# A change to a kernel

A Trainium2 kernel in raw Bass. Each change is traced through the code before it is run; then its result is given, and at the end why.

## The inputs

From the reference program:

~~~python
D_MODEL = 1024
BATCH = 1
SEQ = 128
DEPTH = 2
DEC_BATCH = 1
DEC_SEQ = 256
PAST_LEN = 128
GRID_W = 64
N_MIXERS = 2
EPS = 1e-6
N_MOD = 9
D_FF = 2816
FFN_RES = 0.5
D_RNN = 1280
RG_BLOCKS = 10
RG_BLOCK = D_RNN // RG_BLOCKS
CONV_W = 4
CONV_PAD_L = (CONV_W - 1) // 2
RG_C = 8.0
GLA_HEADS = 4
GLA_QK = D_MODEL // 2
GLA_V = D_MODEL
GLA_DK = GLA_QK // GLA_HEADS
GLA_DV = GLA_V // GLA_HEADS
GLA_RANK = 16
GLA_TAU = 16.0
GLA_CHUNK = 32
GLA_IN = 2 * GLA_QK + 2 * GLA_V + 2 * GLA_RANK
kernel_name = "hybrid_rglru_gla_diffusion_step"
~~~

The reference program's inputs, by name, type and shape:

~~~text
x_prompt: float32 [1, 128, 1024]
x_sample: float32 [1, 256, 1024]
c: float32 [1, 1024]
state_rglru: float32 [1, 1, 2, 1280]
state_gla: float32 [1, 1, 2, 4, 128, 256]
c_ctx: float32 [1024]
ada_w: float32 [2, 1024, 9216]
ada_b: float32 [2, 9216]
norm_g: float32 [2, 3, 1024]
ffn_w_in: float32 [2, 2, 1024, 5632]
ffn_w_out: float32 [2, 2, 2816, 1024]
rg_w_in: float32 [1, 1024, 2560]
rg_conv_w: float32 [1, 4, 1280]
rg_conv_b: float32 [1, 1280]
rg_w_a: float32 [1, 2, 10, 128, 128]
rg_b_a: float32 [1, 2, 1280]
rg_w_i: float32 [1, 2, 10, 128, 128]
rg_b_i: float32 [1, 2, 1280]
rg_lambda: float32 [1, 2, 1280]
rg_w_out: float32 [1, 1280, 1024]
gla_w_in: float32 [1, 1024, 3104]
gla_w_g2: float32 [1, 2, 16, 512]
gla_b_g: float32 [1, 2, 512]
gla_norm: float32 [1, 1024]
gla_w_out: float32 [1, 1024, 1024]
final_norm: float32 [1024]
~~~

## The kernel

This version passes the check below. Parts that the changes do not touch are left out, as marked.

~~~python
from contextlib import ExitStack
import numpy as np
import concourse.bass as bass
from concourse import mybir
F32 = mybir.dt.float32
F32R = mybir.dt.float32r
U8 = mybir.dt.uint8
ACT = mybir.ActivationFunctionType
ALU = mybir.AluOpType
P = 128
D = 1024
DC = D // P
TP, TS = 128, 256
T = TP + TS
# ... lines 15 to 24 left out
HEADS = 4
DV = 256
RANK = 16
TAU = 16.0
QSCALE = float(P) ** -0.5
NT = T // P
LEVELS = [64, 32, 16, 8, 4, 2, 1]
NLEV = len(LEVELS)
# ... lines 33 to 38 left out
X_BANK = [0, 1, 2, 3, 0, 1, 0, 1, 0, 1]
# ... lines 40 to 47 left out
RING = 4
KH = FC // 2
WMAX = KH * P
# ... lines 51 to 56 left out
BASE, WIDTH, COUNT = {}, [], {}
for _name, _n, _w in PHASES:
    assert _n % RING == 0
    BASE[_name], COUNT[_name] = len(WIDTH), _n
# ... lines 61 to 81 left out
def build(nc, d):
    ctx = ExitStack()
    def sb(name, shape, dt=F32, scope=None):
        return (scope or ctx).enter_context(nc.sbuf_tensor(name, shape, dt))
    def sem(name):
        return ctx.enter_context(nc.semaphore(name))
    with ctx:
        x = sb("x", [P, DC, T])
        raw = sb("raw", [P, RING, WMAX])
        w_hi_sb = sb("w_hi_sb", [P, RING, WMAX], F32R)
        w_lo_sb = sb("w_lo_sb", [P, RING, WMAX], F32R)
# ... lines 93 to 96 left out
        mod = mod_all[:, :, :].rearrange("p (l j) c -> p l j c", l=2)
# ... lines 98 to 100 left out
        ones = sb("ones", [P, P])
        eps = sb("eps", [P, 1])
# ... lines 103 to 106 left out
        spare = sb("spare", [P, 8])
        scr = sb("scr", [P, 4, T])
        ss, sq, sq_last = (scr[:, j, :] for j in range(3))
        diag = scr[:, 3, :].rearrange("p (a b) -> p a b", a=NT)
        rstd = sb("rstd", [P, HEADS * NT])
        hbuf_scope = ExitStack()
        h_hi = sb("h_hi", [P, DC, T], F32R, hbuf_scope)
        h_lo = sb("h_lo", [P, DC, T], F32R, hbuf_scope)
# ... lines 115 to 132 left out
        rgy_scope.close()
        gla_scope = ExitStack()
        qk = sb("qk", [P, HEADS, 2, T], F32, gla_scope)
        vt = sb("vt", [P, NT, HEADS * DV], F32, gla_scope)
        sr = sb("sr", [P, DC, T], F32, gla_scope)
        bcum = sb("bcum", [P, HEADS, 2, T], F32, gla_scope)
        ebuf = sb("ebuf", [P, 2, 2, T], F32, gla_scope)
        scores = sb("scores", [P, T], F32, gla_scope)
        qfb = sb("qfb", [P, 2, TS], F32, gla_scope)
        kbar = sb("kbar", [P, 4, P], F32, gla_scope)
# ... lines 143 to 148 stand in the diff
        out_scope.close()
        mask_in = y_out[:, :, :].rearrange("p m t -> p (m t)")[:, 0:NLEV * P]
        sb("span_all", [P, 2 * DC * T + 2 * FC * T], F32, ctx)
        extra = sb("extra", [P, 2 * D], F32, ctx)
# ... lines 153 to 156 left out
        pst = extra[:, 0:2 * DV].rearrange("p (a b) -> p a b", a=2)
        mst = extra[:, 2 * DV:4 * DV].rearrange("p (a b) -> p a b", a=2)
        at = 4 * DV
        bl = extra[:, at:at + 4 * HEADS].rearrange("p (h j) -> p h j", h=HEADS)
        ebl = extra[:, at + 4 * HEADS:at + 6 * HEADS].rearrange("p (h j) -> p h j", h=HEADS)
# ... lines 162 to 168 left out
        bank = [ctx.enter_context(nc.psum_tensor(f"bank{i}", [P, 512], F32)) for i in range(4)]
        wide = ctx.enter_context(nc.psum_tensor("wide", [P, 1024], F32))
        bank += [wide[:, 0:512], wide[:, 512:1024]]
        bank += [ctx.enter_context(nc.psum_tensor(f"bank{i}", [P, 512], F32)) for i in (6, 7)]
# ... lines 173 to 187 left out
        gla_g = sm("gla_g")
        wz = small[:, SMALL["wz"][0]:SMALL["wz"][0] + WZ]
        ident = sm("ident")
# ... lines 191 to 196 left out
        s0_loaded = sem("s0_loaded")
# ... lines 198 to 200 left out
        w_split = sem("w_split")
        w_used = sem("w_used")
        drained = sem("drained")
# ... lines 204 to 257 left out
        zz_drained = sem("zz_drained")
        b_ready = sem("b_ready")
        v_copied = sem("v_copied")
        d_ready = sem("d_ready")
        e_ready = sem("e_ready")
        qkt_ready = sem("qkt_ready")
        s_done = sem("s_done")
        s_drained = sem("s_drained")
        bl_ready = sem("bl_ready")
        ei_ready = sem("ei_ready")
# ... lines 268 to 274 stand in the diff
        u_done = sem("u_done")
        u_copied = sem("u_copied")
        st_ready = sem("st_ready")
        o_done = sem("o_done")
# ... lines 279 to 288 stand in the diff
        og_ready = sem("og_ready")
        class Seq:
            def __init__(self, eng, s):
# ... lines 292 to 299 left out
            def step(self, ins):
                self.mark(ins)
                self.wait()
# ... lines 303 to 311 left out
            if q == 4 and n == TS:
                return ap.rearrange("p (r w) -> p r w", r=ROWS)
            return ap
# ... lines 315 to 324 stand in the diff
            def load_block(src, i, b):
                s = b % RING
                sp.dma_start(raw[:, s, 0:src.shape[2]],
                             src[bass.ds(RING * i + b, 1)].rearrange("a p k -> p (a k)")).then_inc(w_loaded[s], 16)
            def phase(name, src):
                base = BASE[name]
                start = 0 if base else 1
                with sp.Fori(start, COUNT[name] // RING) as i:
                    for b in range(RING):
                        sp.wait_ge(w_split, RING * i + (base + b - RING + 1))
                        load_block(src, i, b)
            sp.dma_start(small[:, :], d["small"]).then_inc(small_loaded, 16)
            sp.dma_start(extra[:, :], d["c_row"].to_broadcast([P, 2 * D])).then_inc(crow_loaded, 16)
# ... lines 338 to 373 left out
        def _(pool):
            seq = Seq(pool, pool_seq)
# ... lines 376 to 391 left out
            def low_y(m):
                pool.wait_ge(rg_yhi, m + 1)
                nc.gpsimd.tensor_tensor(y_lo[:, m, :], y32[:, m, :], y_hi[:, m, :].bitcast(F32),
                                        ALU.subtract).then_inc(rg_yready, 1)
            n_ada = ADA_START
            for f in (0, 1, 2):
# ... lines 398 to 402 left out
                if f == 0:
                    for m in range(RC):
                        pool.wait_ge(rg_scanned, 2 * m + 2)
                        s = s_slot[m % len(s_slot)]
                        nc.gpsimd.tensor_copy(rg_state[:, 0, m:m + 1], s[:, 0, TP - 1:TP])
                        nc.gpsimd.tensor_copy(rg_state[:, 1, m:m + 1], s[:, 1, 0:1]).then_inc(rg_kept, 1)
                        if m >= 2:
# ... lines 410 to 434 stand in the diff
                    nc.gpsimd.tensor_tensor(eq[:, :, 1, :], f[:, :, 1, :], ref_f, ALU.subtract)
# ... lines 436 to 443 stand in the diff
                for j, k in enumerate(ks):
                    w = slice((at + j) * P, (at + j + 1) * P)
                    pe.matmul(out, w_hi_sb[:, slot, w], hi[k], start=start and j == 0, stop=False)
                    pe.matmul(out, w_hi_sb[:, slot, w], lo[k], start=False, stop=False)
                    last = pe.matmul(out, w_lo_sb[:, slot, w], hi[k], start=False,
                                     stop=stop and j == len(ks) - 1)
                return last
            h_chunks = ([h_hi[:, k, :] for k in range(DC)], [h_lo[:, k, :] for k in range(DC)])
# ... lines 452 to 498 left out
            def one_tile_blocks(name, chunks, ks, hi_ready, ready, n0, early=5, together=RING):
                base, n = BASE[name], COUNT[name]
                if base:
                    pe.wait_ge(drained, base)
                arriving(base, ks, chunks, hi_ready, ready, n0, early, bank, together)
                with pe.Fori(1, n // RING) as i:
                    for b in range(RING):
                        pe.wait_ge(drained, RING * i + (base + b - RING + 1))
                        pe.wait_ge(w_split, RING * i + (base + b + 1))
                        tile(bank[b][:, 0:T], b, ks, *chunks, True, True).then_inc(w_used, 1)
# ... lines 509 to 581 left out
            pe.wait_ge(drained, base)
# ... lines 583 to 589 left out
            for b in range(RING, DC):
                pe.wait_ge(drained, base + b - RING + 1)
                pe.wait_ge(w_split, base + b + 1)
                tile(bank[b % RING][:, 0:T], b % RING, range(DC), *h_chunks, True, True).then_inc(w_used, 1)
# ... lines 594 to 596 left out
                for u in ZZ_AT[b - RING]:
                    hd, dr = u // 2, u % 2
                    if u >= 4:
# ... lines 600 to 630 stand in the diff
                    pe.wait_ge(s_drained, n - 1)
                else:
# ... lines 633 to 639 stand in the diff
                    tok = slice(t * P, (t + 1) * P)
                    last = pe.matmul(bank[4 + n % 2][:, tok], e[:, 1, tok], e[:, 0, tok], start=True, stop=True)
                last.then_inc(s_done, 1)
            def turn_keys(hd):
# ... lines 644 to 649 stand in the diff
            def chunk_states(hd):
# ... lines 651 to 656 stand in the diff
                last.then_inc(u_done, 1)
            def outputs(hd):
                pe.wait_ge(st_ready, hd + 1)
                pe.wait_ge(q_ready, hd + 1)
                pe.wait_ge(s_drained, (hd + 1) * (NLEV + 1))
                if hd:
                    pe.wait_ge(o_copied, hd)
                for c in range(2):
                    vc = slice(hd * DV + c * P, hd * DV + (c + 1) * P)
                    cs = slice(c * P, (c + 1) * P)
                    for t in range(NT):
                        tok = slice(t * P, (t + 1) * P)
                        out = bank[6 + c][:, tok]
                        last = pe.matmul(out, vt[:, t, vc], score_buf[hd % 3][:, tok], start=True, stop=t == 0)
                        if t:
                            stok = slice((t - 1) * P, t * P)
                            sf = s0[:, hd, 0, cs] if t == 1 else mst[:, 0, cs]
                            sbk = s0[:, hd, 1, cs] if t == 2 else mst[:, 1, cs]
                            pe.matmul(out, sf, qfb[:, 0, stok], start=False, stop=False)
# ... lines 676 to 717 stand in the diff
        def _(act):
            A = nc.scalar.activation
            seq = Seq(act, act_seq)
            def hi_of(n, i=None, per=0):
# ... lines 722 to 724 left out
                if i is not None or n >= RING:
                    act.wait_ge(w_used, off * RING + (n - RING + 1))
                w = WIDTH[n]
                A(w_hi_sb[:, s, 0:w], raw[:, s, 0:w], ACT.Copy).then_inc(w_hi, 1)
            def ahead(n):
                if n + RING < BLOCKS:
                    hi_of(n + RING)
            def norm_stats(q):
                if q == 0:
                    for m in range(DC - 1):
                        square(0, m)
                        if m == 4:
                            act.wait_ge(masks_loaded, 16)
                            A(masks[:, :, :], mask_in.rearrange("p (a b) -> p a b", a=NLEV),
                              ACT.Copy).then_inc(masks_made, 1)
# ... lines 740 to 750 left out
            def norm_apply(q, tables):
                nc.scalar.preload_act_table_set(tables)
                layer, j = layer_of(q)
# ... lines 754 to 788 left out
            def square(q, m):
# ... lines 790 to 793 left out
                if m == 0:
                    if q:
                        act.wait_ge(sum_done, q)
                    A(ss[:, :], x[:, m, :], ACT.Square).then_inc(sq_made, 1)
                    return
                act.wait_ge(sq_added, (DC - 2) * q + m - 1)
                A(sq[:, :], x[:, m, :], ACT.Square).then_inc(sq_made, 1)
# ... lines 801 to 805 left out
            def copy_states(hd):
                act.wait_ge(u_done, hd + 1)
                if hd:
                    act.wait_ge(state_out, 16 * (hd + 1))
                A(pst[:, :, :], bank[3][:, :].rearrange("p (a b) -> p a b", a=2), ACT.Copy).then_inc(u_copied, 1)
                act.wait_ge(u_copied, hd + 1)
                act.dma_start(d["gla_state"][hd], pst[:, :, :]).then_inc(state_out, 16)
# ... lines 813 to 820 stand in the diff
            A(crow, crow, ACT.Silu).then_inc(crow_ready, 1)
            norm_stats(0)
            act.wait_ge(masks_made, 1)
            norm_apply(0, "silu_and_others")
            A(wz_hi[:, :], wz, ACT.Copy).then_inc(csil_ready, 1)
            ffn_in(0)
            A(rgc[:, 5, :], lam, ACT.Abs).then_inc(act_seq, 1)
            seq.n += 1
            seq.wait()
            A(rgc[:, 6, :], rgc[:, 5, :], ACT.Exp, scale=-1.0).then_inc(rgc_ready, 1)
# ... lines 831 to 836 left out
            def centre_tap(m):
                act.wait_ge(w_used, base + RG_AT["x", m] + 1)
                if m >= 4:
                    act.wait_ge(rg_p, m - 3)
                A(xc[:, m % 4, :], bank[X_BANK[m]][:, 0:T], ACT.Identity, bias=conv_b[:, m:m + 1],
                  scale=conv_w[:, m, 1:2]).then_inc(tap_ready, 1)
# ... lines 843 to 849 left out
            def gates(m):
# ... lines 851 to 853 left out
                for dr in range(2):
                    act.wait_ge(gate_done, GATES_BEFORE[m] + dr + 1)
                    A(bank[6 + dr][:, 0:T], bank[6 + dr][:, 0:T], ACT.Tanh, bias=rgc[:, 0, col[dr]],
                      scale=0.5).then_inc(tanh_a, 1)
                for dr in range(2):
# ... lines 859 to 862 left out
                    A(bank[4 + dr][:, 0:T], bank[4 + dr][:, 0:T], ACT.Tanh, bias=rgc[:, 1, col[dr]],
                      scale=0.5).then_inc(tanh_i, 1)
# ... lines 865 to 868 left out
                    A(a[:, dr, :], bank[6 + dr][:, 0:T], ACT.Exp, bias=rgc[:, 2, col[dr]],
                      scale=rgc[:, 2, col[dr]]).then_inc(gate_read, 1)
# ... lines 871 to 998 left out
            A(zT, bank[4][0:2 * RANK, 0:T], ACT.Copy).then_inc(z_copied, 1)
            for b in range(RING, DC):
                n = BASE["gla_qk"] + b
                act.wait_ge(w_used, n + 1)
                act.wait_ge(drained, n)
                A(qk[:, b // 2, b % 2, :], bank[b % RING][:, 0:T], ACT.Copy,
                  scale=1.0 if b % 2 else QSCALE).then_inc(drained, 1)
                ahead(n)
                for u0 in ZZ_AT[b - RING][::2]:
                    made = seq.value()
                    for u in (u0, u0 + 1):
# ... lines 1010 to 1012 left out
                        seq.mark(A(zz_tmp[u % 4], bank[4 + u % 4][:, 0:T], ACT.Abs,
                                   bias=gla_b[:, u % 2, u // 2:u // 2 + 1]))
                    for u in (u0, u0 + 1):
                        act.wait_ge(act_seq, made + 1 + u % 2)
                        seq.mark(A(zz_tmp[u % 4], zz_tmp[u % 4], ACT.Exp, scale=-1.0))
# ... lines 1018 to 1075 stand in the diff
            only_weights("ffn_out3", 6, 2)
            norm_stats(6)
        @block.vector
        def _(dve):
            V = nc.vector
            seq = Seq(dve, dve_seq)
            def lo_of(n, i=None):
# ... lines 1083 to 1086 left out
                V.tensor_tensor(w_lo_sb[:, s, 0:w], raw[:, s, 0:w], w_hi_sb[:, s, 0:w].bitcast(F32),
                                ALU.subtract).then_inc(w_split, 1)
            def ahead(n):
                if n + RING < BLOCKS:
                    lo_of(n + RING)
            def take_mods(j0, j1, n, src=None):
                dve.wait_ge(ada_used, n)
                bias = ada_b[:, j0:j1].rearrange("p (j a) -> p j a", a=1).to_broadcast([P, j1 - j0, 2])
# ... lines 1095 to 1112 left out
            def make_gain(q):
                layer, j = layer_of(q)
# ... lines 1115 to 1117 left out
            def make_halfgate(f):
                layer, j = f // 2, 2 * (f % 2)
# ... lines 1120 to 1224 left out
            def update_x(m, q, bk, scale_of):
                for t0, n, g in GROUPS:
                    last = V.scalar_tensor_tensor(row_major(x[:, m, t0:t0 + n], q, n),
                                                  col_major(bank[bk][:, t0:t0 + n], q, n), scale_of(m, g),
                                                  row_major(x[:, m, t0:t0 + n], q, n), ALU.mult, ALU.add)
                last.then_inc(x_ready, 1)
            def ffn_out(f, ada=None):
                base = BASE[f"ffn_out{f}"]
                for b in range(2 * DC):
# ... lines 1234 to 1237 left out
                    if b % 2:
                        m = b // 2
                        dve.wait_ge(w_used, base + b + 1)
                        update_x(m, None, m % 2, lambda m, g: halfgate[:, f, m, g:g + 1])
                        n_x[0] += 1
                        dve.wait_ge(x_ready, n_x[0])
                        V.sem_inc(drained, 2)
                    if 0 < b < 2 * DC - 1:
# ... lines 1246 to 1256 stand in the diff
                    if b < DC - 1:
                        ahead(base + b)
                    if 0 < b < DC - 1:
                        add_square(norm_q, b)
            def rg_constants():
                dve.wait_ge(rgc_ready, 1)
                V.tensor_scalar(rgc[:, 7, :], rgc[:, 6, :], 1.0, None, ALU.add).then_inc(rgc_ready, 1)
                dve.wait_ge(csil_ready, 2)
                seq.step(V.tensor_tensor(wz_lo[:, :], wz, wz_hi[:, :].bitcast(F32), ALU.subtract))
# ... lines 1266 to 1275 left out
                V.tensor_scalar(rgc[:, 0:2, :], sm("gate_b").rearrange("p (a b) -> p a b", a=2), 0.5, None,
                                ALU.mult).then_inc(rgc_ready, 1)
# ... lines 1278 to 1365 left out
            def outputs(m):
                dve.wait_ge(rg_sum, m + 1)
                dve.wait_ge(gelu_ready, m + 1)
                V.tensor_tensor(y32[:, m, :], a_slot[m % 4][:, 0, :], gate[:, m, :], ALU.mult).then_inc(rg_yc, 1)
# ... lines 1370 to 1488 left out
            outputs(6)
# ... lines 1490 to 1492 left out
            both_ways(8)
            outputs(7)
            both_ways(9)
# ... lines 1496 to 1502 stand in the diff
                take_mods(n_ada, n_ada + ADA_IN[f], n_ada + ADA_IN[f])
                n_ada += ADA_IN[f]
                make_gain(f + 2)
# ... lines 1506 to 1511 left out
            def take_qk(b):
                dve.wait_ge(w_used, BASE["gla_qk"] + b + 1)
                V.tensor_scalar(qk[:, b // 2, b % 2, :], bank[b % RING][:, 0:T], 1.0 if b % 2 else QSCALE, None,
                                ALU.mult).then_inc(drained, 1)
# ... lines 1516 to 1541 left out
            last.then_inc(bl_ready, 1)
            dve.wait_ge(masks_made, 1)
            def merge(n):
                hd, l = divmod(n, NLEV + 1)
                buf = score_buf[hd % 3]
                dve.wait_ge(s_done, n + 1)
                ps = bank[4 + n % 2][:, 0:T]
                if l == 0:
                    if hd == 3:
                        dve.wait_ge(o_done, 1)
                    V.tensor_scalar(buf, ps, 2.0, None, ALU.mult).then_inc(s_drained, 1)
                else:
                    dve.wait_ge(s_drained, n)
                    mask = masks[:, l - 1:l, :].to_broadcast([P, NT, P])
                    V.copy_predicated(buf.rearrange("p (a b) -> p a b", a=NT), mask,
                                      ps.rearrange("p (a b) -> p a b", a=NT)).then_inc(s_drained, 1)
            def states_before(hd):
                dve.wait_ge(u_done, hd + 1)
                dve.wait_ge(s0_loaded, 16)
                for j in range(2):
# ... lines 1562 to 1579 stand in the diff
                    qs = qk[:, hd, 0:1, TP:T].to_broadcast([P, 2, TS])
                    V.tensor_tensor(qfb[:, :, :], qfb[:, :, :], qs, ALU.mult).then_inc(q_ready, 1)
                if s in TURN_AT:
                    hd = TURN_AT.index(s)
                    dve.wait_ge(ei_ready, hd + 1)
                    k0 = qk[:, hd, 1:2, 0:P].to_broadcast([P, 2, P])
# ... lines 1586 to 1628 stand in the diff
            norm(6)
def lay_out(i):
    c_ = np.ascontiguousarray
# ... lines 1632 to 1657 left out
    o["rg_out"] = m_tiles(i["rg_w_out"][0])
    w = i["gla_w_in"][0]
    qk = m_tiles(w[:, 0:1024]).reshape(2, HEADS, P, DC * P)
    o["gla_qk"] = c_(np.stack([qk[0], qk[1]], axis=1).reshape(2 * HEADS, P, DC * P))
    o["gla_v"] = c_(w[:, 1024:2048].reshape(DC, P, 1024))
    o["gla_r"] = m_tiles(w[:, 2048:3072])
    o["gla_out"] = m_tiles(i["gla_w_out"][0])
    o["s0"] = c_(i["state_gla"][0, 0].transpose(2, 1, 0, 3).reshape(P, HEADS * 2 * DV))
    g2 = np.zeros((2 * RANK, 2, HEADS * P), np.float32)
    for dr in range(2):
# ... lines 1668 to 1697 left out
~~~

## The check

Each version is built for the chip and then run in the instruction-level simulator with its race detector on. The run must end, and the outputs must be finite and agree with the reference within bounds. A version can fail by a data race, a semaphore race, a deadlock, NaN or inf, wrong values, a read of memory that it has not written, or a refusal by the build. The simulator fills memory that was never written with NaN and refuses most reads of bytes that still belong to an earlier tile.

## Change 1, to the kernel above

~~~diff
--- before.py
+++ after.py
@@ -143,6 +143,11 @@
         kbar_t = sb("kbar_t", [P, 4, P], F32, gla_scope)
         wg2 = sb("wg2", [2 * RANK, 2, HEADS * P], F32, gla_scope)
         gla_scope.close()
+        og_scope = ExitStack()
+        og_lo = sb("og_lo", [P, DC, T], F32R, og_scope)
+        sb("og_gap", [P, 2 * DC, T], F32, og_scope)
+        og_hi = sb("og_hi", [P, DC, T], F32R, og_scope)
+        og_scope.close()
         hbuf_scope.close()
         out_scope = ExitStack()
         y_out = sb("y_out", [P, DC, T], F32, out_scope)
@@ -268,7 +273,7 @@
         kbar_ready = sem("kbar_ready")
         qe_ready = sem("qe_ready")
         q_ready = sem("q_ready")
-        odiag = sem("odiag")
+        ofactor = sem("ofactor")
         obc = sem("obc")
         kt_done = sem("kt_done")
         kt_copied = sem("kt_copied")
@@ -279,10 +284,11 @@
         o_copied = sem("o_copied")
         r_copied = sem("r_copied")
         state_out = sem("state_out")
-        osum = sem("osum")
+        r_tanh = sem("r_tanh")
+        v_taken = sem("v_taken")
+        half_g = sem("half_g")
         osum_done = sem("osum_done")
         ostd = sem("ostd")
-        osr = sem("osr")
         osg = sem("osg")
         og = sem("og")
         oghi = sem("oghi")
@@ -315,10 +321,17 @@
         ZZ_AT = [(0, 1, 2, 3), (4, 5), (6, 7), ()]
         zz_tmp = [tmp_a[:, 0, 0:T], tmp_a[:, 1, 0:T], ss[:, :], sq[:, :]]
         V_BANKS = [0, 1, 2, 3, 6, 7]
-        TURN_AT, STATE_AT, OUT_AT, SUM_AT = [8, 10, 12, 14], [9, 11, 13, 15], [10, 12, 14], [12, 14]
+        LEVELS_AT, n = [], 0
+        for count in (3, 2, 3, 2, 3, 2, 3, 2, 2, 2, 2, 2, 2, 2, 0, 0, 0):
+            LEVELS_AT.append(range(n, n + count))
+            n += count
+        assert n == HEADS * (NLEV + 1)
+        TURN_AT, STATE_AT, OUT_AT, SUM_AT = [8, 10, 11, 13], [9, 11, 12, 14], [9, 11, 12, 14], [10, 12, 14]
+        GAIN_AT = [10, 12, 14]
+        GLA_OUT_BANK = [0, 2, 3, 1]
+        e_slot = [ebuf[:, 0, :, :], ebuf[:, 1, :, :], raw[:, 0:2, DC * P:WMAX], raw[:, 2:4, DC * P:WMAX]]
         score_buf = [tmp_b[:, 0, 0:T], tmp_b[:, 1, 0:T], scores[:, :]]
-        osum_ps = bank[1][:, T:T + HEADS * NT]
-        diags = [diag[:, :, :]] + [b[:, :].rearrange("p (a b) -> p a b", a=NT) for b in (sq_last, ss, sq)]
+        osum_ps = [bank[1][:, T + hd * NT:T + (hd + 1) * NT] for hd in range(HEADS - 1)] + [bank[5][:, T:T + NT]]
         block = ctx.enter_context(nc.Block())
         @block.sync
         def _(sp):
@@ -410,25 +423,15 @@
                             low_y(m - 2)
                     for m in (RC - 2, RC - 1):
                         low_y(m)
-            def squares(hd):
-                pool.wait_ge(o_copied, hd + 1)
-                if hd:
-                    pool.wait_ge(osum_done, hd)
-                nc.gpsimd.tensor_tensor(ss[:, :], qk[:, hd, 0, :], qk[:, hd, 0, :], ALU.mult)
-                nc.gpsimd.tensor_tensor(sq[:, :], qk[:, hd, 1, :], qk[:, hd, 1, :], ALU.mult).then_inc(osum, 1)
             for hd in range(HEADS):
                 pool.wait_ge(b_ready, 2 * hd + 2)
-                if hd == HEADS - 1:
-                    squares(0)
                 for l, s in enumerate(LEVELS):
                     n = hd * NLEV + l
-                    if hd == HEADS - 1 and l == 3:
-                        squares(1)
-                    if n >= 2:
-                        pn = n - 2
+                    if n >= 4:
+                        pn = n - 4
                         pool.wait_ge(s_done, pn // NLEV * (NLEV + 1) + pn % NLEV + 2)
                     f, b = (bcum[:, hd, j, :].rearrange("p (n h s) -> p n h s", h=2, s=s) for j in range(2))
-                    eq, ek = (ebuf[:, n % 2, j, :].rearrange("p (n h s) -> p n h s", h=2, s=s) for j in range(2))
+                    eq, ek = (e_slot[n % 4][:, j, :].rearrange("p (n h s) -> p n h s", h=2, s=s) for j in range(2))
                     nb = T // (2 * s)
                     ref_f = f[:, :, 0, s - 1:s].to_broadcast([P, nb, s])
                     ref_b = b[:, :, 1, 0:1].to_broadcast([P, nb, s])
@@ -436,8 +439,6 @@
                     nc.gpsimd.tensor_tensor(eq[:, :, 0, :], b[:, :, 0, :], ref_b, ALU.subtract)
                     nc.gpsimd.tensor_tensor(ek[:, :, 0, :], ref_f, f[:, :, 0, :], ALU.subtract)
                     nc.gpsimd.tensor_tensor(ek[:, :, 1, :], ref_b, b[:, :, 1, :], ALU.subtract).then_inc(d_ready, 1)
-            for hd in range(2, HEADS):
-                squares(hd)
         @block.tensor
         def _(pe):
             def tile(out, slot, ks, hi, lo, start, stop, at=0):
@@ -600,31 +601,35 @@
                         pe.wait_ge(zz_drained, u - 3)
                     pe.matmul(bank[4 + u % 4][:, 0:T], wg2[:, dr, hd * P:(hd + 1) * P], zT, start=True,
                               stop=True).then_inc(zz_done, 1)
-            def value_block(b):
+            def value_part(b, t):
                 base = BASE["gla_v"]
-                pe.wait_ge(w_split, base + b + 1)
-                if b == 0:
-                    pe.wait_ge(drained, base)
+                if t == 0:
+                    pe.wait_ge(w_split, base + b + 1)
+                    if b == 0:
+                        pe.wait_ge(drained, base)
                 s = b % RING
-                for t in range(NT):
-                    tok = slice(t * P, (t + 1) * P)
-                    if b == 0 and t == NT - 1:
-                        pe.wait_ge(zz_drained, 2 * HEADS)
-                    for half in range(2):
-                        out = bank[V_BANKS[2 * t + half]][:, :]
-                        c = slice(512 * half, 512 * half + 512)
-                        pe.matmul(out, h_hi[:, b, tok], w_hi_sb[:, s, c], start=b == 0, stop=False)
-                        pe.matmul(out, h_hi[:, b, tok], w_lo_sb[:, s, c], start=False, stop=False)
-                        last = pe.matmul(out, h_lo[:, b, tok], w_hi_sb[:, s, c], start=False, stop=b == DC - 1)
-                last.then_inc(w_used, 1)
-            def r_block(b):
-                n = BASE["gla_r"] + b
-                if b < 2:
-                    pe.wait_ge(drained, BASE["gla_r"])
-                else:
-                    pe.wait_ge(r_copied, b - 1)
-                pe.wait_ge(w_split, n + 1)
-                tile(bank[b % 2][:, 0:T], b % RING, range(DC), *h_chunks, True, True).then_inc(w_used, 1)
+                tok = slice(t * P, (t + 1) * P)
+                if b == 0 and t == NT - 1:
+                    pe.wait_ge(zz_drained, 2 * HEADS)
+                for half in range(2):
+                    out = bank[V_BANKS[2 * t + half]][:, :]
+                    c = slice(512 * half, 512 * half + 512)
+                    pe.matmul(out, h_hi[:, b, tok], w_hi_sb[:, s, c], start=b == 0, stop=False)
+                    pe.matmul(out, h_hi[:, b, tok], w_lo_sb[:, s, c], start=False, stop=False)
+                    last = pe.matmul(out, h_lo[:, b, tok], w_hi_sb[:, s, c], start=False, stop=b == DC - 1)
+                if t == NT - 1:
+                    last.then_inc(w_used, 1)
+            def r_part(b, half):
+                if half == 0:
+                    if b < 2:
+                        pe.wait_ge(v_copied, b + 1)
+                    else:
+                        pe.wait_ge(r_copied, b - 1)
+                    pe.wait_ge(w_split, BASE["gla_r"] + b + 1)
+                ks = range(DC // 2 * half, DC // 2 * half + DC // 2)
+                last = tile(bank[b % 2][:, 0:T], b % RING, ks, *h_chunks, half == 0, half == 1, ks[0])
+                if half:
+                    last.then_inc(w_used, 1)
             def level(n):
                 hd, l = divmod(n, NLEV + 1)
                 if n >= 2:
@@ -633,7 +638,7 @@
                     pe.wait_ge(zz_drained, 2 * HEADS)
                 if l:
                     pe.wait_ge(qkt_ready, hd * NLEV + l)
-                    e = ebuf[:, (hd * NLEV + l - 1) % 2, :, :]
+                    e = e_slot[(hd * NLEV + l - 1) % 4]
                 else:
                     e = qk[:, hd, :, :]
                 for t in range(NT):
@@ -644,6 +649,8 @@
                 pe.wait_ge(kbar_ready, hd + 1)
                 if hd:
                     pe.wait_ge(st_ready, hd)
+                else:
+                    pe.wait_ge(v_copied, 3)
                 for j in range(4):
                     last = pe.transpose(bank[2][:, j * P:(j + 1) * P], kbar[:, j, :], ident)
                 last.then_inc(kt_done, 1)
@@ -651,6 +658,9 @@
                 pe.wait_ge(kt_copied, hd + 1)
                 if hd:
                     pe.wait_ge(u_copied, hd)
+                else:
+                    pe.wait_ge(s0_loaded, 16)
+                    pe.wait_ge(v_taken, 3)
                 for j, t in enumerate((0, 0, 1, 2)):
                     last = pe.matmul(bank[3 - j // 2][:, (j % 2) * DV:(j % 2 + 1) * DV], kbar_t[:, j, :],
                                      vt[:, t, hd * DV:(hd + 1) * DV], start=True, stop=True)
@@ -676,42 +686,83 @@
                             last = pe.matmul(out, sbk, qfb[:, 1, stok], start=False, stop=True)
                 last.then_inc(o_done, 1)
             def output_sums(hd, r_blocks):
-                pe.wait_ge(osum, hd + 1)
-                pe.wait_ge(r_copied, r_blocks // 2 * 2)
+                pe.wait_ge(o_copied, hd + 1)
+                if hd < HEADS - 1:
+                    pe.wait_ge(r_copied, r_blocks // 2 * 2)
+                else:
+                    pe.wait_ge(s_drained, HEADS * (NLEV + 1))
                 for t in range(NT):
                     tok = slice(t * P, (t + 1) * P)
-                    out = osum_ps[:, hd * NT + t:hd * NT + t + 1]
+                    out = osum_ps[hd][:, t:t + 1]
                     pe.matmul(out, ss[:, tok], ones[:, 0:1], start=True, stop=False)
                     last = pe.matmul(out, sq[:, tok], ones[:, 0:1], start=False, stop=True)
                 last.then_inc(osum_done, 1)
+            def spread(hd):
+                pe.wait_ge(ofactor, 1 if hd < HEADS - 1 else 2)
+                if hd < 2:
+                    pe.wait_ge(s_drained, HEADS * (NLEV + 1))
+                else:
+                    pe.wait_ge(o_copied, HEADS)
+                for t in range(NT):
+                    n = hd * NT + t
+                    last = pe.matmul(bank[4 + hd][:, t * P:(t + 1) * P], rstd[:, n:n + 1].to_broadcast([P, P]), ident,
+                                     start=True, stop=True)
+                last.then_inc(obc, 1)
             for s in range(2 * DC):
+                levels = list(LEVELS_AT[s])
+                if s == 2 * DC - 1:
+                    spread(0)
+                    spread(1)
                 if s < DC:
-                    value_block(s)
+                    for t in range(NT):
+                        value_part(s, t)
+                        if len(levels) > (1 if s < DC - 1 else 2) - (t > 0):
+                            level(levels.pop(0))
                 else:
-                    r_block(s - DC)
-                level(2 * s)
-                level(2 * s + 1)
-                if s == DC + 1:
-                    pe.wait_ge(s0_loaded, 16)
+                    r_part(s - DC, 0)
+                    if s in STATE_AT:
+                        chunk_states(STATE_AT.index(s))
+                    if levels:
+                        level(levels.pop(0))
+                    r_part(s - DC, 1)
+                for n in levels:
+                    level(n)
+                if s in SUM_AT:
+                    output_sums(SUM_AT.index(s), s - DC + 1)
                 if s in OUT_AT:
                     outputs(OUT_AT.index(s))
-                if s in SUM_AT:
-                    output_sums(SUM_AT.index(s), s - DC + 1)
                 if s in TURN_AT:
                     turn_keys(TURN_AT.index(s))
-                if s in STATE_AT:
-                    chunk_states(STATE_AT.index(s))
-            outputs(HEADS - 1)
-            for hd in range(len(SUM_AT), HEADS):
-                output_sums(hd, DC)
-            for hd in range(HEADS):
-                pe.wait_ge(odiag, hd + 1)
-                if hd == 0:
-                    pe.wait_ge(o_copied, HEADS)
-                    pe.wait_ge(u_copied, HEADS)
-                pe.matmul(bank[4 + hd][:, 0:T], ones[:, :], diags[hd].rearrange("p a b -> p (a b)"), start=True,
-                          stop=True).then_inc(obc, 1)
-            one_tile_blocks("gla_out", h_chunks, range(DC), oghi, og_ready, 0)
+            spread(2)
+            output_sums(HEADS - 1, DC)
+            base = BASE["gla_out"]
+            og_chunks = ([og_hi[:, k, :] for k in range(DC)], [og_lo[:, k, :] for k in range(DC)])
+            pe.wait_ge(r_copied, DC - 1)
+            pe.wait_ge(st_ready, HEADS)
+            pe.wait_ge(u_copied, HEADS)
+            for b in range(RING - 1):
+                pe.wait_ge(w_split, base + b + 1)
+            for k in range(DC):
+                if k == 4:
+                    spread(HEADS - 1)
+                w = slice(k * P, (k + 1) * P)
+                pe.wait_ge(oghi, k + 1)
+                for b in range(RING - 1):
+                    out = bank[GLA_OUT_BANK[b]][:, 0:T]
+                    pe.matmul(out, w_hi_sb[:, b, w], og_chunks[0][k], start=k == 0, stop=False)
+                    pe.matmul(out, w_lo_sb[:, b, w], og_chunks[0][k], start=False, stop=False)
+                pe.wait_ge(og_ready, k + 1)
+                for b in range(RING - 1):
+                    last = pe.matmul(bank[GLA_OUT_BANK[b]][:, 0:T], w_hi_sb[:, b, w], og_chunks[1][k], start=False,
+                                     stop=k == DC - 1)
+                    if k == DC - 1:
+                        last.then_inc(w_used, 1)
+            pe.wait_ge(r_copied, DC)
+            for b in range(RING - 1, DC):
+                pe.wait_ge(w_split, base + b + 1)
+                if b >= RING:
+                    pe.wait_ge(drained, base + b - RING + 1)
+                tile(bank[GLA_OUT_BANK[b % RING]][:, 0:T], b % RING, range(DC), *og_chunks, True, True).then_inc(w_used, 1)
             ffn(3, 5)
             norm(6)
         @block.scalar
@@ -813,8 +864,44 @@
             def copy_outputs(hd):
                 act.wait_ge(o_done, hd + 1)
                 for c in range(2):
-                    last = A(qk[:, hd, c, :], bank[6 + c][:, 0:T], ACT.Copy)
-                last.then_inc(o_copied, 1)
+                    A(qk[:, hd, c, :], bank[6 + c][:, 0:T], ACT.Copy)
+                if hd:
+                    act.wait_ge(osum_done, hd)
+                A(ss[:, :], bank[6][:, 0:T], ACT.Square)
+                A(sq[:, :], bank[7][:, 0:T], ACT.Square).then_inc(o_copied, 1)
+            def level_exp(n):
+                hd, l = divmod(n, NLEV + 1)
+                if l:
+                    k = hd * NLEV + l - 1
+                    act.wait_ge(d_ready, k + 1)
+                    A(e_slot[k % 4], e_slot[k % 4], ACT.Exp, scale=1.0 / TAU).then_inc(e_ready, 1)
+            def key_factors(hd):
+                if hd == 0:
+                    act.wait_ge(bl_ready, 1)
+                    A(ebl, bl[:, :, 2:4], ACT.Exp)
+                else:
+                    act.wait_ge(kt_copied, hd)
+                for j, (t, dr) in enumerate(((0, 0), (0, 1), (1, 0), (2, 1))):
+                    last = A(kbar[:, j, :], bcum[:, hd, dr, t * P:(t + 1) * P], ACT.Exp, bias=bl[:, hd, j:j + 1],
+                             scale=-1.0 / TAU)
+                last.then_inc(ei_ready, 1)
+            def copy_keys(hd):
+                act.wait_ge(kt_done, hd + 1)
+                A(kbar_t[:, :, :], bank[2][:, :].rearrange("p (a b) -> p a b", a=4), ACT.Copy).then_inc(kt_copied, 1)
+                if hd:
+                    act.wait_ge(o_done, hd)
+                for j in range(2):
+                    last = A(qfb[:, j, :], bcum[:, hd, j, TP:T], ACT.Exp, scale=1.0 / TAU)
+                last.then_inc(qe_ready, 1)
+            def r_gate(b):
+                act.wait_ge(w_used, BASE["gla_r"] + b + 1)
+                A(sr[:, b, :], bank[b % 2][:, 0:T], ACT.Tanh, scale=0.5).then_inc(r_tanh, 1)
+            def high_og(m):
+                act.wait_ge(og, m + 1)
+                A(og_hi[:, m, :], sr[:, m, :], ACT.Copy).then_inc(oghi, 1)
+            def og_std(n, a, b, ps):
+                act.wait_ge(osum_done, n)
+                A(rstd[:, a:b], ps, ACT.Sqrt, bias=eps[:, :], scale=1.0 / DV).then_inc(ostd, 1)
             act.wait_ge(small_loaded, 16)
             A(csil[:, :, :], csm, ACT.Silu).then_inc(csil_ready, 1)
             act.wait_ge(crow_loaded, 16)
@@ -1018,58 +1105,47 @@
                     for u in (u0, u0 + 1):
                         act.wait_ge(act_seq, made + 3 + u % 2)
                         A(zz_tmp[u % 4], zz_tmp[u % 4], ACT.Ln, bias=1.0).then_inc(sp_ready, 1)
+                if b >= DC - 2:
+                    level_exp(LEVELS_AT[0][b - DC + 3])
             for s in range(2 * DC):
-                for n in (2 * s, 2 * s + 1):
-                    hd, l = divmod(n, NLEV + 1)
-                    if l:
-                        n = hd * NLEV + l - 1
-                        act.wait_ge(d_ready, n + 1)
-                        e = ebuf[:, n % 2, :, :]
-                        A(e, e, ACT.Exp, scale=1.0 / TAU).then_inc(e_ready, 1)
-                if s - 1 in TURN_AT:
-                    hd = TURN_AT.index(s - 1)
-                    act.wait_ge(kt_done, hd + 1)
-                    A(kbar_t[:, :, :], bank[2][:, :].rearrange("p (a b) -> p a b", a=4), ACT.Copy
-                      ).then_inc(kt_copied, 1)
-                    if hd:
-                        act.wait_ge(o_done, hd)
-                    for j in range(2):
-                        last = A(qfb[:, j, :], bcum[:, hd, j, TP:T], ACT.Exp, scale=1.0 / TAU)
-                    last.then_inc(qe_ready, 1)
-                if s - 1 in STATE_AT:
-                    copy_states(STATE_AT.index(s - 1))
+                if s == DC:
+                    nc.scalar.preload_act_table_set("exp_and_others")
                 if s - 1 in OUT_AT:
                     copy_outputs(OUT_AT.index(s - 1))
+                if s - 1 in TURN_AT:
+                    copy_keys(TURN_AT.index(s - 1))
                 if s in TURN_AT:
-                    hd = TURN_AT.index(s)
-                    if hd == 0:
-                        act.wait_ge(bl_ready, 1)
-                        A(ebl, bl[:, :, 2:4], ACT.Exp)
-                    if hd:
-                        act.wait_ge(kt_copied, hd)
-                    for j, (t, dr) in enumerate(((0, 0), (0, 1), (1, 0), (2, 1))):
-                        last = A(kbar[:, j, :], bcum[:, hd, dr, t * P:(t + 1) * P], ACT.Exp, bias=bl[:, hd, j:j + 1],
-                                 scale=-1.0 / TAU)
-                    last.then_inc(ei_ready, 1)
+                    key_factors(TURN_AT.index(s))
+                for n in LEVELS_AT[s + 1][:2]:
+                    level_exp(n)
+                if s in STATE_AT:
+                    copy_states(STATE_AT.index(s))
+                if s == 2 * DC - 1:
+                    for m in range(4):
+                        high_og(m)
+                    nc.scalar.preload_act_table_set("exp_and_others")
+                    r_gate(DC - 1)
+                    nc.scalar.preload_act_table_set("sqrt_and_others")
+                    og_std(HEADS, (HEADS - 1) * NT, HEADS * NT, osum_ps[HEADS - 1])
+                    for m in (4, 5):
+                        high_og(m)
+                    ahead(BASE["gla_v"] + s)
+                    break
                 ahead(BASE["gla_v"] + s)
                 if s == DC - 1:
                     act.wait_ge(w_used, BASE["gla_r"])
                     for j in range(3):
-                        last = A(vt[:, j // 2, 512 * (j % 2):512 * (j % 2) + 512], bank[V_BANKS[j]][:, :], ACT.Copy)
-                    last.then_inc(v_copied, 1)
+                        A(vt[:, j // 2, 512 * (j % 2):512 * (j % 2) + 512], bank[V_BANKS[j]][:, :], ACT.Copy
+                          ).then_inc(v_copied, 1)
                 if s >= DC:
-                    act.wait_ge(w_used, BASE["gla_v"] + s + 1)
-                    A(sr[:, s - DC, :], bank[s % 2][:, 0:T], ACT.Copy).then_inc(r_copied, 1)
-            copy_states(HEADS - 1)
-            act.wait_ge(r_copied, DC)
-            A(sr[:, :, :], sr[:, :, :], ACT.Silu).then_inc(osr, 1)
-            copy_outputs(HEADS - 1)
-            nc.scalar.preload_act_table_set("sqrt_and_others")
-            act.wait_ge(osum_done, HEADS)
-            A(rstd[:, :], osum_ps, ACT.Sqrt, bias=eps[:, :], scale=1.0 / DV).then_inc(ostd, 1)
-            for m in range(DC):
-                act.wait_ge(og, m + 1)
-                A(h_hi[:, m, :], sr[:, m, :], ACT.Copy).then_inc(oghi, 1)
+                    r_gate(s - DC)
+                for n in LEVELS_AT[s + 1][2:]:
+                    level_exp(n)
+                if s == SUM_AT[-1]:
+                    nc.scalar.preload_act_table_set("sqrt_and_others")
+                    og_std(HEADS - 1, 0, (HEADS - 1) * NT, bank[1][:, T:T + (HEADS - 1) * NT])
+            for m in (6, 7):
+                high_og(m)
             only_weights("gla_out", 5, 1)
             norm(5, "silu_and_others")
             ffn_in(3)
@@ -1246,11 +1322,11 @@
                         ahead(base + b)
                     if b % 2 and 0 < b // 2 < DC - 1:
                         add_square(f + 1 if f == 0 else f + 2 if f < 3 else 6, b // 2)
-            def mixer_out(name, layer, q, norm_q, first_bank=0):
+            def mixer_out(name, layer, q, norm_q, banks):
                 base = BASE[name]
                 for b in range(DC):
                     dve.wait_ge(w_used, base + b + 1)
-                    update_x(b, q, (first_bank + b) % (RING + first_bank), lambda m, g: mod[:, layer, 5 * DC + m, g:g + 1])
+                    update_x(b, q, banks[b % len(banks)], lambda m, g: mod[:, layer, 5 * DC + m, g:g + 1])
                     n_x[0] += 1
                     dve.wait_ge(x_ready, n_x[0])
                     V.sem_inc(drained, 1)
@@ -1496,7 +1572,7 @@
             outputs(8)
             outputs(9)
             V.sem_inc(drained, len(RG_SEQ))
-            mixer_out("rg_out", 0, 1, 2, RING)
+            mixer_out("rg_out", 0, 1, 2, [4, 5, 6, 7, 0, 1, 2, 3])
             norm(2)
             for f in (1, 2):
                 ffn_in(f, n_ada)
@@ -1562,18 +1638,45 @@
                     last = V.scalar_tensor_tensor(mst[:, j, :], s0[:, hd, j, :], ebl[:, hd, j:j + 1],
                                                   bank[2][:, j * DV:(j + 1) * DV], ALU.mult, ALU.add)
                 last.then_inc(st_ready, 1)
+            def level_keys(n):
+                hd, l = divmod(n, NLEV + 1)
+                if l:
+                    k = hd * NLEV + l - 1
+                    dve.wait_ge(e_ready, k + 1)
+                    V.tensor_tensor(e_slot[k % 4], e_slot[k % 4], qk[:, hd, :, :], ALU.mult).then_inc(qkt_ready, 1)
+            def take_values(j):
+                dve.wait_ge(w_used, BASE["gla_r"])
+                V.tensor_copy(vt[:, j // 2, 512 * (j % 2):512 * (j % 2) + 512], bank[V_BANKS[j]][:, :]
+                              ).then_inc(v_taken, 1)
+            def gated_r(b):
+                dve.wait_ge(r_tanh, b + 1)
+                V.scalar_tensor_tensor(sr[:, b, :], sr[:, b, :], 1.0, bank[b % 2][:, 0:T], ALU.add, ALU.mult
+                                       ).then_inc(r_copied, 1)
+            def gains(hd):
+                dve.wait_ge(o_copied, hd + 1)
+                dve.wait_ge(r_copied, 2 * hd + 2)
+                dve.wait_ge(half_g, 1)
+                for m in (2 * hd, 2 * hd + 1):
+                    V.scalar_tensor_tensor(sr[:, m, :], qk[:, hd, m % 2, :], spare[:, m:m + 1], sr[:, m, :],
+                                           ALU.mult, ALU.mult).then_inc(osg, 1)
+            def factors(n, a, b):
+                dve.wait_ge(ostd, n)
+                V.reciprocal(rstd[:, a:b], rstd[:, a:b]).then_inc(ofactor, 1)
+            def normed(hd):
+                dve.wait_ge(obc, hd + 1)
+                for m in (2 * hd, 2 * hd + 1):
+                    dve.wait_ge(osg, m + 1)
+                    V.tensor_tensor(sr[:, m, :], sr[:, m, :], bank[4 + hd][:, 0:T], ALU.mult).then_inc(og, 1)
+            def low_og(hd):
+                for m in (2 * hd, 2 * hd + 1):
+                    dve.wait_ge(oghi, m + 1)
+                    V.tensor_tensor(og_lo[:, m, :], sr[:, m, :], og_hi[:, m, :].bitcast(F32),
+                                    ALU.subtract).then_inc(og_ready, 1)
+            V.tensor_scalar(spare[:, 0:DC], gla_g, 0.5, None, ALU.mult).then_inc(half_g, 1)
+            for n in LEVELS_AT[0]:
+                level_keys(n)
             for s in range(2 * DC):
-                if s - 1 in STATE_AT:
-                    states_before(STATE_AT.index(s - 1))
-                for n in (2 * s, 2 * s + 1):
-                    hd, l = divmod(n, NLEV + 1)
-                    if l:
-                        k = hd * NLEV + l - 1
-                        dve.wait_ge(e_ready, k + 1)
-                        e = ebuf[:, k % 2, :, :]
-                        V.tensor_tensor(e, e, qk[:, hd, :, :], ALU.mult).then_inc(qkt_ready, 1)
-                    if n:
-                        merge(n - 1)
+                here, ahead_of = list(LEVELS_AT[s]), list(LEVELS_AT[s + 1])
                 if s - 1 in TURN_AT:
                     hd = TURN_AT.index(s - 1)
                     dve.wait_ge(qe_ready, hd + 1)
@@ -1586,43 +1689,41 @@
                     V.tensor_tensor(kbar[:, 0:2, :], kbar[:, 0:2, :], k0, ALU.mult)
                     k12 = qk[:, hd, 1, P:T].rearrange("p (a b) -> p a b", a=2)
                     V.tensor_tensor(kbar[:, 2:4, :], kbar[:, 2:4, :], k12, ALU.mult).then_inc(kbar_ready, 1)
+                if ahead_of:
+                    level_keys(ahead_of.pop(0))
+                if s in STATE_AT:
+                    states_before(STATE_AT.index(s))
+                if s == DC - 1:
+                    for j in range(3, 6):
+                        take_values(j)
+                for n in here:
+                    merge(n)
+                    if ahead_of:
+                        level_keys(ahead_of.pop(0))
+                for n in ahead_of:
+                    level_keys(n)
+                if s == 2 * DC - 1:
+                    break
                 ahead(BASE["gla_v"] + s)
-                if s == DC - 1:
-                    dve.wait_ge(w_used, BASE["gla_r"])
-                    for j in range(3, 6):
-                        last = V.tensor_copy(vt[:, j // 2, 512 * (j % 2):512 * (j % 2) + 512], bank[V_BANKS[j]][:, :])
-                    seq.step(last)
-                    dve.wait_ge(v_copied, 1)
-                    V.sem_inc(drained, DC)
-            states_before(HEADS - 1)
-            merge(4 * (NLEV + 1) - 1)
-            dve.wait_ge(osr, 1)
-            for m in range(DC):
-                if m == DC - 2:
-                    dve.wait_ge(o_copied, HEADS)
-                V.scalar_tensor_tensor(sr[:, m, :], qk[:, m // 2, m % 2, :], gla_g[:, m:m + 1], sr[:, m, :],
-                                       ALU.mult, ALU.mult).then_inc(osg, 1)
-            dve.wait_ge(ostd, 1)
-            dve.wait_ge(st_ready, HEADS)
-            V.sem_inc(drained, DC)
-            seq.step(V.reciprocal(rstd[:, :], rstd[:, :]))
-            for hd in range(HEADS):
-                V.tensor_tensor(diags[hd], ident.rearrange("p (a b) -> p a b", a=1).to_broadcast([P, NT, P]),
-                                rstd[:, hd * NT:(hd + 1) * NT].rearrange("p (a b) -> p a b", b=1
-                                                                         ).to_broadcast([P, NT, P]),
-                                ALU.mult).then_inc(odiag, 1)
-            dve.wait_ge(osg, DC)
-            for hd in range(HEADS + 1):
-                if hd < HEADS:
-                    dve.wait_ge(obc, hd + 1)
-                    for m in (2 * hd, 2 * hd + 1):
-                        V.tensor_tensor(sr[:, m, :], sr[:, m, :], bank[4 + hd][:, 0:T], ALU.mult).then_inc(og, 1)
-                if hd:
-                    for m in (2 * hd - 2, 2 * hd - 1):
-                        dve.wait_ge(oghi, m + 1)
-                        V.tensor_tensor(h_lo[:, m, :], sr[:, m, :], h_hi[:, m, :].bitcast(F32),
-                                        ALU.subtract).then_inc(og_ready, 1)
-            mixer_out("gla_out", 1, 4, 5)
+                if s >= DC:
+                    gated_r(s - DC)
+                if s in GAIN_AT:
+                    gains(GAIN_AT.index(s))
+            factors(1, 0, (HEADS - 1) * NT)
+            normed(0)
+            normed(1)
+            low_og(0)
+            low_og(1)
+            gated_r(DC - 1)
+            gains(HEADS - 1)
+            normed(2)
+            low_og(2)
+            ahead(BASE["gla_v"] + 2 * DC - 1)
+            factors(2, (HEADS - 1) * NT, HEADS * NT)
+            normed(HEADS - 1)
+            low_og(HEADS - 1)
+            V.sem_inc(drained, 2 * DC)
+            mixer_out("gla_out", 1, 4, 5, GLA_OUT_BANK)
             norm(5)
             ffn_in(3)
             ffn_out(3)
~~~

### Trace

1. The hunks in order.
 - `og_lo`, `og_gap` and `og_hi` overlay the region of `gla_scope`.
 - `odiag`, `osum` and `osr` go. `ofactor`, `r_tanh`, `v_taken` and `half_g` arrive.
 - New schedules `LEVELS_AT`, `TURN_AT`, `STATE_AT`, `OUT_AT`, `SUM_AT`, `GAIN_AT` and `GLA_OUT_BANK`. `e_slot` has four slots, two of them in the tail of `raw`. `osum_ps[3]` moves to bank 5.
 - Pool: `squares` goes, and the ring distance becomes 4.
 - PE: value and r blocks are split. `spread` (banks 4 to 7) replaces the diagonal products. The first three gla_out blocks interleave over k.
 - ACT: squares, tanh gate, `og_std`, `high_og`.
 - DVE: `take_values`, `gated_r`, `gains`, `factors`, `normed`, `low_og`; one `sem_inc(drained, 2 * DC)`; `mixer_out` takes a bank list.

2. Level counts: 3+2+3+2+3+2+3+2 = 20, plus six twos = 32 = `HEADS * (NLEV + 1)`. There are 17 entries, so `LEVELS_AT[s + 1]` at s=15 is index 16, legal and empty. Blocks 8 to 13 hold levels 20 to 31.

3. Does the tail of `raw` have the right size? KH = 22/2 = 11 and WMAX = 1408. 1408-1024 = 384 = T, so `raw[:, 0:2, DC * P:WMAX]` is [128, 2, 384]. The gla blocks load 1024 columns and miss it. An ffn_out3 load is gated by `w_split` increments that DVE issues after its last merge, which waited `s_done` 32. Pool's first write there, k=2, follows `b_ready` 2, which stems from gla work after ffn_out2. The lines that produce `b_ready` are left out.

4. Slot reuse. Pool at n=4 waits `s_done` 0+0+2 = 2, so level 1 (k=0) is done. At n=21, pn=17 and the wait is 2*8+3+2 = 21, level 20, which carries k=17. At n=27, pn=23 gives 3*8+2+2 = 28, level 27, which carries k=23. All are exact.

5. Can ACT running a block ahead deadlock? In s=8 it needs levels 22 and 23 (k=19, 20). Pool's k=20 needs k=16, level 19, from block 7. In the 2-then-3 case, the last exp of block s+1 needs only the first level of block s, whose product was made in block s-1. Before the loop, ACT makes levels 1 and 2 at b=6 and 7, and DVE covers the same range. No cycle appears.

6. Values. ACT evacuates banks 0, 1 and 2 with one `v_copied` each; DVE takes 3, 6 and 7 with `v_taken`. `r_part(0,0)` waits 1, `r_part(1,0)` waits 2, `turn_keys(0)` waits 3 before bank 2. `chunk_states(0)` waits `v_taken` 3 before bank 3 and before reading `vt`; `outputs(0)` on banks 6 and 7 comes later on PE. This closes.

7. Head pipeline. At s=9 PE `chunk_states(0)` needs `kt_copied` 1, made by ACT at s=9 from `kt_done` of s=8. DVE gives `q_ready` and `st_ready`, then PE runs `outputs(0)`. At s=11 ACT runs `copy_keys(1)` before `key_factors(2)`, whose wait is `kt_copied` 2. At s=12 ACT `copy_outputs(1)` needs `osum_done` 1 from PE s=10, and PE then meets `o_copied` 2 in `output_sums(1)`. At s=14 `chunk_states(3)` needs `kt_copied` 4, `output_sums(2)` needs `r_copied` 6 from DVE s=13, and `outputs(3)` needs `s_drained` 32. Every producer is reachable. `mst` is rewritten only after `u_done`, which PE issues after the previous `outputs`.

8. Bank 1. `output_sums(0)` at s=10 waits `r_copied` 2, so r block 1 is out of bank 1. At s=12 and 14 the waits are 4 and 6. ACT's `og_std(3, ...)` reads columns 384 to 392. Could `r_part(7,0)` overwrite beside it? PE first runs `spread(0)` with `wait_ge(ofactor, 1)`, which follows `ostd` 1. That orders it.

9. Overlays. qk has 8T elements per partition, so `og_lo` lies on qk. The gap of 16T covers vt (3072 = 8T) and sr; `og_hi` lies on bcum. `low_og(0)` and `low_og(1)` overwrite heads 0 and 1, whose `gains` ran at s=10 and 12. Head 3's `gains` precede `low_og(3)` on DVE, with `osg`, `obc` and `oghi` waits between. Pool's bcum reads ended with the last `d_ready`, passed before any `og`. No growth results.

10. Tail order. ACT at s=15: `copy_outputs(3)`, `high_og` 0 to 3, `r_gate(7)`, `og_std(4, ...)`, `high_og` 4 and 5. DVE: `factors`, `normed(0)`, `normed(1)`, `low_og` twice, `gated_r(7)`, `gains(3)`, `normed(2)`, `low_og(2)`. PE: `spread(0)`, `spread(1)`, `r_part(7)`, `spread(2)`, `output_sums(3)`. These interlock without a cycle. `ahead` at s=15 is kept on ACT and DVE, so gla_out block 3 is split. `drained` gets 16, equal to the former 8+8, then one per block.

11. Bank 5 in that tail. `spread(1)` writes `bank[5][:, 0:384]`; DVE reads it in `normed(1)`: `V.tensor_tensor(sr[:, m, :], sr[:, m, :], bank[4 + hd][:, 0:T], ALU.mult)`. `output_sums(3)` writes `bank[5][:, T:T + NT]`, the same bank on all quadrants. What holds PE back? Its waits are `o_copied` 4 and `s_drained` 32. The first is made by ACT before `high_og(0)`; the second precedes `factors`. Between them PE also waits `r_copied` 6, `w_split` for r block 7, and `ofactor` 1 in `spread(2)`. All can be met before `normed(1)` ends, so no edge runs from that DVE read to the PE write.

12. Do disjoint columns save it? The Trainium skill (PSUM) states that a TensorE write and a VectorE read in one bank × quadrant collide even on disjoint columns, and that guards go by bank. Timing gives distance: `r_part(7)` is 24 matmuls of 384 columns, against four DVE operations of 384 elements. The overlap is therefore unlikely in time, but it is not excluded by a semaphore. ACT's read of bank 5 is safe: `high_og(3)` waited `og` 4.

13. Remaining banks. gla_out uses 0, 2 and 3 after `r_copied` 7, `st_ready` 4 and `u_copied` 4; bank 1 waits `r_copied` 8. `spread(2)` and `spread(3)` follow `o_copied` 4. Block 4 waits `drained` base+1, the first update on bank 0. `ss` and `sq` are rewritten by norm 5 only after ACT waited `osum_done` 4.

14. Arithmetic. silu(r) = 0.5·r·(1+tanh(r/2)); `gated_r` makes (tanh+1)·r and `spare` holds gla_g/2. `spread` uses rstd as a broadcast stationary with identity, giving rstd per token on every partition. The values agree.

15. No hang, wrong value or unwritten read was found. The one open place is bank 5: `output_sums(3)` on PE against `normed(1)` on DVE, unordered though probably apart in time. If the detector judges PSUM order by bank, the version fails there; if by bytes or by actual overlap, it passes. The forecast leans to the race, with considerable doubt.

Verdict before the run: it fails with a data race (chance of passing: 48 in 100).

### Result

The version failed with a data race.

~~~text
PsumBankConflict: PSUM bank conflict (core 0): PE WRITE(wide) and the earlier DVE READ(wide) both use PSUM bank 5, partitions 0-31, and nothing orders them: the earlier instruction is DVE instruction #1521 and engine PE is only synchronized with DVE instructions through #1517.
Prior Instruction I-9121 : DVE TensorTensor wait:S[osg]>=4 out=[dt.float32@sr_set+1152:[[3072, 128], [1, 384]]] in=[dt.float32@sr_set+1152:[[3072, 128], [1, 384]], dt.float32@wide_set+512:[[1024, 128], [1, 384]]] op=AluOpType.mult  update:S[og]++1
Current Instruction I-4495 :  PE Matmult wait:S[s_drained]>=32 out=[dt.float32@wide_set+896:[[1024, 128], [1, 1]]] in=[dt.float32@ones_set:[[128, 128], [1, 1]], dt.float32@scr_set:[[1536, 128], [1, 128]]] start_tensor_calc=True stop_tensor_calc=False tile_size=(128, 128) tile_position=(0, 0) 
~~~

## Trying a fix

Step 11 found it: #1521 (`osg` >= 4) is the second bank 5 read of `normed(1)`, and #1517 fits the reciprocal behind `ofactor` 1. `output_sums(3)` needs an edge after both reads; `og` 4 supplies it, leaving the layout alone.

~~~diff
--- before.py
+++ after.py
@@ -692,4 +692,5 @@
                 else:
                     pe.wait_ge(s_drained, HEADS * (NLEV + 1))
+                    pe.wait_ge(og, 4)
                 for t in range(NT):
                     tok = slice(t * P, (t + 1) * P)
~~~

`og` reaches 4 only when `normed(0)` and `normed(1)` have completed. They need `obc` 2 and `osg` 4, which PE and DVE give before `output_sums(3)`, so no cycle forms. Later `og` increments come from DVE after the counted four, which keeps the wait safe. Banks 1, 4, 6 and 7 appear guarded on the printed lines. The remaining risk is a second fault behind this one, in left-out code or the overlays; it looks small. Chance of passing: 88 in 100.

The patched version passed the check.

The run confirms that with `og` 4 ahead of `output_sums(3)` the check finds no fault; the patched version was not run on a chip. The wait cures the fault: it orders PE behind both reads of `normed(1)` and keeps the bank layout. It gives up the overlap of those sums, and of the PE work queued behind them, with `normed(0)` and `normed(1)`. Bank 1 behind `r_copied` 8 would be another place for them, not run.

## Why change 1 failed

The rule is by bank and partitions, so disjoint columns do not help. The PSUM page of the Trainium skill gives it for a chip too: an overlapping pair collides. 24 matmuls of `r_part(7)` likely separate the two accesses in time, so actual harm is unclear (not run). Before change 1 the sums of all heads lay in bank 1, and `r_copied` 8 held head 3's back until the last r block was out.

The trace in hindsight. Steps 11 and 12 decided it, and both hold: the pair on bank 5 and the rule by bank. The recounts hold: `s_done` 2, 21 and 28, the `r_copied` thresholds 2, 4 and 6, the 24 matmuls, and 8+8 for `drained`. The doubt in step 15, whether the detector judges "by bytes or by actual overlap", is settled: it judges by bank and by ordering edges. Step 3 left the lines behind `b_ready` unseen, and the patched version, which keeps `e_slot`, shows no fault there in the simulator.

To carry over. When a small PSUM result is parked in the unused columns of a bank, list every other engine's access to that bank in the same 32-partition quadrants, at whatever columns, and find for each an ordering through semaphores that puts it before or after the new write; a long stretch of matmuls between them is not such an ordering.
